# A change to a kernel

A Trainium2 kernel in raw Bass. Each change is traced through the code before it is run; then its result is given, and at the end why.

## The inputs

From the reference program:

~~~python
D_MODEL = 1024
BATCH = 1
SEQ = 512
DEPTH = 1
HEAD_DIM = 64
ATTN_HEADS = 8
ATTN_KV_HEADS = 2
ATTN_GROUP = ATTN_HEADS // ATTN_KV_HEADS
RET_HEADS = 8
ATTN_WIDTH = ATTN_HEADS * HEAD_DIM
KV_WIDTH = ATTN_KV_HEADS * HEAD_DIM
RET_WIDTH = RET_HEADS * HEAD_DIM
MIX_WIDTH = ATTN_WIDTH + RET_WIDTH
IN_PROJ = ATTN_WIDTH + 2 * KV_WIDTH + 4 * RET_WIDTH
WINDOW = 128
BLOCK = 128
RET_CHUNK = 128
ROPE_THETA = 10000.0
D_FF = -(-8 * D_MODEL // (3 * 256)) * 256
EPS = 1e-6
NEG_INF = -1e30
D_FF_2 = 2816
MLSTM_HEADS = 4
MLSTM_DQK = 128
MLSTM_DV = 256
MLSTM_CHUNK = 64
CONV_WIDTH = 4
FOX_HEADS = 16
FOX_DH = 64
FOX_BLOCK = 128
N_MOD = 9
MLSTM_QK = MLSTM_HEADS * MLSTM_DQK
MLSTM_V = MLSTM_HEADS * MLSTM_DV
FOX_W = FOX_HEADS * FOX_DH
MIX_SPLITS = (MLSTM_QK, MLSTM_QK, MLSTM_V, MLSTM_V, MLSTM_HEADS, MLSTM_HEADS, FOX_W, FOX_W, FOX_W, FOX_HEADS, D_MODEL, D_MODEL)
MIX_WIDTH_2 = 2 * MLSTM_QK + 2 * MLSTM_V + 2 * MLSTM_HEADS + 3 * FOX_W + FOX_HEADS + 2 * D_MODEL
def setup_inputs(seed=0):
    out = dict(first_inputs(seed))
    for name, value in second_inputs(seed + 1).items():
        if name != "x":
            out[name + "_2"] = value
    return out
def setup_inputs(seed=0):
    import zlib
    import numpy as np
    out = dict(_drawn_inputs(seed))
    spreads = {}
    factors = {'attn_norm_w': 2.814,
     'q_norm_w': 8.0,
     'k_norm_w': 8.0,
     'attn_sink': 8.0,
     'ret_norm_w': 6.735,
     'ffn_norm_w': 4.19,
     'b_ada_2': 4.579,
     'ffn1_norm_g_2': 8.0,
     'mix_norm_g_2': 8.0,
     'conv_b_2': 64.0,
     'mlstm_norm_g_2': 64.0,
     'fox_q_norm_g_2': 8.0,
     'fox_k_norm_g_2': 8.0,
     'ffn2_norm_g_2': 8.0,
     'conv_w_2': 8.0}
    for name, (base, spread) in spreads.items():
        noise = np.random.default_rng([zlib.crc32(name.encode()), seed]).standard_normal(out[name].shape)
        drawn = base * np.exp(spread * noise) if base else spread * noise
        out[name] = __import__('jax').numpy.asarray(drawn.astype(out[name].dtype))
    for name, factor in factors.items():
        out[name] = (out[name] * factor).astype(out[name].dtype)
    return out
~~~

## The kernel

This version passes the check below. Parts that the changes do not touch are left out, as marked.

~~~python
from contextlib import ExitStack
import numpy as np
import concourse.bass as bass
from concourse import mybir
F32 = mybir.dt.float32
F32R = mybir.dt.float32r
BF16 = mybir.dt.bfloat16
ALU = mybir.AluOpType
ACT = mybir.ActivationFunctionType
AX = mybir.AxisListType
P = 128
S = 512
D = 1024
KC = D // P
NB = S // P
DH = 64
FF = 2816
FC = FF // P
HALF = FC // 2
WC = KC * P
DC = HALF * P
EPS = 1e-6
NEG = -1e30
AH = 8
RH = 8
MH = 4
# ... lines 27 to 35 left out
SLAB = {}
TILE = {}
# ... lines 38 to 41 left out
    SLAB[_name], TILE[_name] = _n, _q
# ... lines 43 to 46 left out
for _name, _count in (("attn_norm", KC), ("ffn_norm", KC), ("ffn1_norm", KC), ("mix_norm", KC), ("ffn2_norm", KC),
                      ("q_norm", 1), ("k_norm", 1), ("ret_norm", RH // 2), ("sink", AH), ("decay_f", RH),
                      ("decay_b", RH), ("b_ada", NMOD * KC), ("b_gates", 1), ("b_mlstm", 6 * MH),
                      ("conv_w", 2 * MH * CONV), ("conv_b", 2 * MH), ("mlstm_norm", 2 * MH), ("b_fox", 24),
                      ("fox_q", FH // 2), ("fox_k", FH // 2), ("b_merge", 16), ("sel", MH), ("selp", FH // 2)):
    COL[_name] = _c
    _c += _count
# ... lines 54 to 60 stand in the diff
        def sb(name, shape, dt=F32, scope=ctx):
            return scope.enter_context(nc.sbuf_tensor(name, shape, dt))
        sems = {}
        def sem(name):
            if name not in sems:
                sems[name] = ctx.enter_context(nc.semaphore(name))
            return sems[name]
        def primed(count):
            return count + 1
        h = sb("h", [P, KC * S])
        xh = sb("xh", [P, KC, S], F32R)
        xl = sb("xl", [P, KC, S], F32R)
        raw = sb("raw", [P, 2, DC])
        whi = sb("whi", [P, 2, DC], F32R)
        wlo = sb("wlo", [P, 2, DC], F32R)
# ... lines 76 to 89 left out
        tmp = (sqn[:, 0, :], sqn[:, 1, :], ssum[:])
# ... lines 91 to 102 left out
        crow = sb("crow", [P, D], F32, ffs)
# ... lines 104 to 122 left out
        qall = sb("qall", [P, AH // 2, S], F32, abs_)
# ... lines 124 to 135 left out
        kf = sb("kf", [P, S], F32, abs_)
# ... lines 137 to 143 left out
        mls = ExitStack()
        ghi = sb("ghi", [P, KC * 96], F32R, mls)
        glo = sb("glo", [P, KC * 96], F32R, mls)
        zg = sb("zg", [96, S], F32, mls)
        zt = sb("zt", [96, S], F32, mls)
# ... lines 149 to 154 stand in the diff
        msm = sb("msm", [96, S], BF16, mls)
        arow = sb("arow", [MH, S], F32, mls)
        acol = sb("acol", [P, NB * MH], F32, mls)
        qz = sb("qz", [P, 2, S + CONV - 1], F32, mls)
# ... lines 159 to 205 left out
        QT = 1 + AH // 2
        def keys(b):
            return max(0, b - 1), min(NB - 1, b + 1)
        def halves(e):
            return slice(e * DH, e * DH + DH), slice(DH - e * DH, P - e * DH)
        def window(k):
            lo, hi = keys(k // 2)
# ... lines 213 to 224 stand in the diff
            return ("gates", 1) if r == 3 else ("mm_done", SLAB[FIRST[r]] + 2)
        block = ctx.enter_context(nc.Block())
        @block.sync
        def _(sp):
            for name in PRIMED:
                sp.sem_inc(sem(name), 1)
            def load(n, s, src, width):
                if not isinstance(n, int) or n >= 2:
                    sp.wait_ge(sem("w_lo"), primed(n - 1))
# ... lines 234 to 236 left out
            def load_wide(i, per, n0, k):
                n = n0 - downs_before(n0) + k
                src = w_in[n] if i is None else w_in[bass.ds(i * per + n, 1)].rearrange("a p n -> (a p) n")
# ... lines 240 to 269 left out
                    sp.dma_start(crow[:], c_in).then_inc(sem("c_in"), 16)
# ... lines 271 to 302 left out
        def _(pool):
            def low_loop(n0, count, width):
                with pool.Fori(0, count // 2) as i:
                    for s in range(2):
# ... lines 307 to 337 stand in the diff
        def _(pe):
            def slab(n, s, b, uses, ih, il, chunks, first=True, last=True, ready=None, part=None):
                lo, hi = part or (0, len(chunks))
                if lo == 0:
                    pe.wait_ge(sem("w_lo"), primed(n + 1))
                if lo == 0 and first:
# ... lines 344 to 353 stand in the diff
                        mm = nc.tensor.matmul(proj[b][:], w[:, s, W], v[:, k, :], start=first and j == 0 and a == 0,
                                              stop=last and j == len(chunks) - 1 and a == 2, skip_group_check=True)
                if hi == len(chunks):
                    mm.then_inc(sem("mm_done"), 1)
            def wide(name, i, per, s, ready=None, ih=xh, il=xl, part=None):
                slab(i * per + (SLAB[name] + s), s % 2, s % 2, i * (per // 2) + (TILE[name] + s) // 2, ih, il,
                     range(KC), ready=ready, part=part)
# ... lines 361 to 370 left out
                        pe.wait_ge(sem("z_lo"), primed(KC * r + k + 1))
# ... lines 372 to 389 left out
                pe.wait_ge(sem("w_lo"), primed(SLAB[FIRST[r]] + s + 1))
                unscaled(r, lambda k: whi[:, s, k * P:(k + 1) * P], lambda k: wlo[:, s, k * P:(k + 1) * P], dst, at, j, "mm_done")
            def down(run):
                with pe.Fori(0, KC // 2) as i:
                    for s in range(2):
                        for f in range(2):
                            n = i * 4 + (SLAB[f"down{run}"] + 2 * s + f)
                            slab(n, f, s, i + (TILE[f"down{run}"] + s) // 2, acth, actl,
                                 range(f * HALF, f * HALF + HALF), first=f == 0, last=f == 1,
                                 ready=("act_lo", run * FC))
# ... lines 400 to 444 left out
                        pe.wait_ge(sem("y_lo"), primed(t * 2 - 1))
# ... lines 446 to 454 left out
                pe.wait_ge(sem(f"evac{j}"), primed(t * 2 + (TILE["ret"] // 2 + 1)))
# ... lines 456 to 465 left out
            def ret_scores():
                for b in range(NB):
                    for e in range(2):
                        H, B = slice(e * DH, e * DH + DH), slice(b * P, (b + 1) * P)
# ... lines 470 to 481 left out
            def ret_inner(t):
                pe.wait_ge(sem("ret_decayed"), t * 2 + 2)
                for b in range(NB):
                    for e in range(2):
                        H, B = slice(e * DH, e * DH + DH), slice(b * P, (b + 1) * P)
                        nc.tensor.matmul(bank[4][H, B], rvtok[:, b, H], prob[:, e, B], start=b == 0, stop=False, skip_group_check=True)
            def ret_cross(t):
# ... lines 489 to 491 left out
                for c in range(NB):
                    for e in range(2):
                        H, C = slice(e * DH, e * DH + DH), slice(c * P, (c + 1) * P)
                        at = 1 + e * NB * DH + c
# ... lines 496 to 499 left out
                pe.wait_ge(sem("y_lo"), primed(t * 2 + 1))
                pe.wait_ge(sem("ret_sq"), t + 1)
                nc.tensor.matmul(bank[7][:], blk[:], rsq[:], start=True, stop=True).then_inc(sem("ret_ss"), 1)
            def mixing_step(t, more=True):
                for b in range(NB):
# ... lines 505 to 508 left out
                    if b == 1:
                        wide("ret", t, 4, 1, part=(0, 3))
# ... lines 511 to 518 stand in the diff
                        for j, lo, hi in RET_BESIDE[b]:
                            wide("ret", t, 4, j, part=(lo, hi))
# ... lines 521 to 525 left out
                pe.wait_ge(sem("evac0"), primed(t * 2 + (TILE["ret"] // 2 + 2)))
# ... lines 527 to 534 left out
            for p in range(N_ATT):
# ... lines 536 to 541 left out
                wide("att", 0, 2, p, part=(0, KC // 2))
                if p == 1:
                    pe.wait_ge(sem("const_ready"), 1)
                sums_and_turn(p - 1)
# ... lines 546 to 551 stand in the diff
                mixing_step(t)
            mixing_step(AH // 2 - 1, more=False)
            for s, lo, hi in ((0, 0, 2), (0, 2, KC - 1), (1, 0, KC // 2), (0, KC - 1, KC), (1, KC // 2, KC)):
                if (s, lo) == (0, 2):
                    ret_sum(AH // 2 - 1)
                wide("out", 0, 2, s, ready=("y_lo", 0), ih=yh, il=yl, part=(lo, hi))
            with pe.Fori(0, N_OUT // 2 - 1) as i:
                for s in range(2):
                    wide("out", i, 2, s + 2, ih=yh, il=yl)
# ... lines 561 to 567 stand in the diff
                for s in range(2, 4):
                    ff_slab(run, 0, s)
                with pe.Fori(0, FC // 2 - 1) as i:
# ... lines 571 to 578 left out
            unscaled(3, lambda k: ghi[:, k * 96:(k + 1) * 96], lambda k: glo[:, k * 96:(k + 1) * 96], bank[4][0:96, :], 2, 1, "gates",
                     rows=96)
# ... lines 581 to 594 left out
            def mlstm_head(hd):
                head = sel[:, bass.ds(hd, 1), :].rearrange("p a n -> p (a n)")
                for s in range(2, 5):
                    wide("mlstm", hd, 6, s)
                for j in range(2):
                    pe.wait_ge(sem(f"evac{j}"), primed(hd * 3 + (TILE["mlstm"] // 2 + 2)))
                    transpose_values(mvT[:, j, :], bank[2 + j], "m_turned")
                wide("mlstm", hd, 6, 5, part=(0, KC // 2))
                pe.wait_ge(sem("sel_ready"), MH)
                pe.wait_ge(sem("m_rows"), 6)
                nc.tensor.matmul(bank[4][:], head, msM[:], start=True, stop=True).then_inc(sem("m_bcast"), 1)
                nc.tensor.matmul(bank[5][:], head, msm[:], start=True, stop=True).then_inc(sem("m_bcast"), 1)
                for b in range(NB):
                    tr = nc.tensor.transpose(bank[6][:, b * MH:(b + 1) * MH], arow[:, b * P:(b + 1) * P], ident[0:MH, 0:MH])
                tr.then_inc(sem("m_acol"), 1)
                wide("mlstm", hd, 6, 5, part=(KC // 2, KC))
                pe.wait_ge(sem("m_qk"), primed(hd * 2 + 2))
                pe.wait_ge(sem("m_v"), hd * 2 + 2)
                mlstm_scores(hd, 0)
                mlstm_scores(hd, 1)
                pe.wait_ge(sem("m_acols"), hd + 1)
                for b in range(NB):
                    mlstm_values(hd, b)
                    if b + 2 < NB:
                        mlstm_scores(hd, b + 2)
                wide("mlstm", hd, 6, 6)
                wide("mlstm", hd, 6, 7, part=(0, 6))
                pe.wait_ge(sem("m_sq"), hd + 1)
# ... lines 623 to 629 stand in the diff
            def fox_scores(t, tt, b):
# ... lines 631 to 635 left out
                for e in range(2):
                    H = slice(e * DH, e * DH + DH)
                    nc.tensor.matmul(bank[2 + e][:, 0:W], fq[H, tt, b * P:W], fk[H, tt, 0:W], start=True, stop=False,
                                     skip_group_check=True)
                for e in range(2):
                    H = slice(e * DH, e * DH + DH)
# ... lines 642 to 653 left out
            def fox_values(t, b):
# ... lines 655 to 657 left out
                    pe.wait_ge(sem("yb_lo"), primed(t))
                for j in range(b + 1):
                    for e in range(2):
                        H = slice(e * DH, e * DH + DH)
# ... lines 662 to 720 left out
        def _(act):
            def split(i, per, n0, k, width):
                s = (n0 + k) % 2
                act.wait_ge(sem(f"raw_in{s}"), i * (8 * per) + ((n0 + k) // 2 * 16 + 16))
                if not isinstance(i, int) or i * per + n0 + k >= 2:
                    act.wait_ge(sem("mm_done"), i * per + (n0 + k - 1))
                nc.scalar.activation(whi[:, s, 0:width], raw[:, s, 0:width], ACT.Copy).then_inc(sem("w_hi"), 1)
# ... lines 728 to 753 left out
            def norm(r, shift=None, splits={}):
                act.wait_ge(sem("norm_sum"), primed(r + 1))
                inverse_root("norm", r, bank[6][:], rstd[:], D)
                for c in range(KC):
                    if c in splits:
                        split(0, 2, SLAB[FIRST[r]] + 2, splits[c], WC)
                    name, count = chunk_free(r, c)
                    act.wait_ge(sem("x_scaled"), KC * (r - 1) + c + 1)
                    act.wait_ge(sem(name), count)
                    if shift is None:
# ... lines 764 to 775 stand in the diff
                return c1("attn_norm", m)
            act.wait_ge(sem("cols_in"), 16)
            split(0, 2, 0, 0, WC)
# ... lines 779 to 817 left out
            def ret_query_decays(t):
                for d in range(2):
                    at = (t * 2 + d) * P
                    nc.scalar.activation(xi[:, at:at + P], rel[:, (2 + d) * P:(3 + d) * P], ACT.Exp,
                                         scale=lgp[:, d * 4 + t:d * 4 + t + 1]).then_inc(sem("ret_consts"), 1)
            def ret_key_decays():
                for d in range(2):
                    H = slice(d * DH, d * DH + DH)
# ... lines 826 to 900 left out
            def ff_step(run, i0):
                def step(i, ahead):
                    for jj in range(2):
# ... lines 904 to 908 left out
                        act.wait_ge(sem("evac1"), primed(i * 2 + (TILE[f"ff{run}"] // 2 + 2 * i0 + jj + 1)))
                        nc.scalar.activation(chunk(acth, j), aprod[:, jj, :], ACT.Copy).then_inc(sem("act_hi"), 1)
                return step
            def ff_first(run):
                n = SLAB[f"ff{run}"]
                act.wait_ge(sem("evac0"), primed(TILE[f"ff{run}"] // 2 + 1))
                if run > 0:
                    act.wait_ge(sem("z_bias"), (0, 1, 5)[run])
# ... lines 917 to 935 stand in the diff
                    act.preload_act_table_set("natural_log_exp_and_others")
# ... lines 937 to 942 left out
            norm(1, splits=FF_SPLITS)
            ff_steps(0, "down0")
            steps("down0", 4, N_DOWN // 4, down_step(2, "down0", scale_of(2)), "ff1")
# ... lines 946 to 952 stand in the diff
            nc.scalar.activation(zi[:], zt[64:64 + MH, :], ACT.Identity, bias=fb[64:64 + MH, 2:3]).then_inc(sem("gates_out"), 1)
            act.wait_ge(sem("g_abs"), 1)
# ... lines 955 to 965 stand in the diff
                nc.scalar.activation(qz[:, j, CONV - 1:], proj[j][:], ACT.Identity,
                                     bias=c1("b_mlstm", i * 6 + s)).then_inc(sem(f"evac{j}"), 1)
                split(i, 6, SLAB["mlstm"], s + 2, WC)
            def mlstm_weight(hd, b):
                act.wait_ge(sem("m_weighted"), primed(hd * NB + max(b - 1, 0)))
                a = acol[:, bass.ds(hd + b * MH, 1)]
# ... lines 972 to 978 stand in the diff
                    act.wait_ge(sem("m_turned"), primed(hd * 2))
# ... lines 980 to 985 stand in the diff
                    act.wait_ge(sem("m_values"), primed(hd * NB))
                    nc.scalar.activation(qk[:, j, :], cv[:, j, :], ACT.Silu).then_inc(sem("m_qk"), 1)
# ... lines 988 to 990 left out
                nc.scalar.activation(so[:, 0, :], proj[0][:], ACT.Identity,
                                     bias=c1("b_mlstm", hd * 6 + 4)).then_inc(sem("evac0"), 1)
# ... lines 993 to 1010 left out
                nc.scalar.activation(so[:, 1, :], proj[1][:], ACT.Identity,
                                     bias=c1("b_mlstm", hd * 6 + 5)).then_inc(sem("evac1"), 1)
# ... lines 1013 to 1033 left out
                for j in range(2):
                    act.wait_ge(sem("m_gated"), primed(hd * 2 + (j + 1)))
                    nc.scalar.activation(chunk(yah, hd * 2 + j), hn[:, j, :], ACT.Copy).then_inc(sem("m_yhi"), 1)
            def fox_tile(p, i, s, j, later=False):
                matmuls(i * 6 + (SLAB["fox"] + s + 1))
                act.wait_ge(sem("f_qk"), primed(p * 2))
                bias = c1("b_fox", i * 6 + s)
                nc.scalar.activation(fsq[:, j, :], proj[s % 2][:], ACT.Square, bias=bias)
                nc.scalar.activation(fraw[:, j, :], proj[s % 2][:], ACT.Identity, bias=bias).then_inc(sem(f"evac{s % 2}"), 1)
                if not later:
# ... lines 1044 to 1054 stand in the diff
                W = (k // 2 + 1) * P
                act.wait_ge(sem("negmax"), t * 8 + (UA + k + 1))
# ... lines 1057 to 1065 left out
            def fox_values(i, s):
                matmuls(i * 6 + (SLAB["fox"] + s + 1))
                nc.scalar.activation(fvraw[:], proj[s % 2][:], ACT.Identity,
                                     bias=c1("b_fox", i * 6 + s)).then_inc(sem(f"evac{s % 2}"), 1)
# ... lines 1070 to 1074 left out
            def merge_tile(j):
# ... lines 1076 to 1078 left out
                else:
                    nc.scalar.activation(sg[:, j // 2, :], proj[0][:], ACT.Identity,
                                         bias=c1("b_merge", j // 2)).then_inc(sem("evac0"), 1)
# ... lines 1082 to 1126 left out
            def merge_step(i, ahead):
                n = SLAB["merge"] + 4
                for j in range(2):
                    matmuls(i * 4 + (n + 2 * j + 1))
                    act.wait_ge(sem("evac1"), primed(i * 2 + (TILE["merge"] // 2 + j + 1)))
                    nc.scalar.activation(sg[:, j, :], proj[0][:], ACT.Sigmoid,
                                         bias=c1("b_merge", i * 2 + (j + 2))).then_inc(sem("evac0"), 1)
# ... lines 1134 to 1150 left out
        def _(dve):
# ... lines 1152 to 1162 left out
            def z_low(r, m, weight):
                dve.wait_ge(sem("z_hi"), m + (KC * r + 1))
                V.scalar_tensor_tensor(chunk(xl, m), chunk(h, m), weight(m), chunk(xh, m).bitcast(F32), ALU.mult,
                                       ALU.subtract).then_inc(sem("z_lo"), 1)
# ... lines 1167 to 1197 stand in the diff
            dve.wait_ge(sem("cols_in"), 16)
            for c in range(KC):
# ... lines 1200 to 1208 left out
            def att_scaled(p):
                matmuls(p + 1)
                if p == 0:
                    dve.wait_ge(sem("norm_rstd"), 1)
                if p > 1:
                    dve.wait_ge(sem("rope_raw"), p - 1)
                V.tensor_tensor(pT[:, p % 2, :] if p < QT else vraw[:], proj[p % 2][:], rstd[:], ALU.mult).then_inc(sem(f"evac{p % 2}"), 1)
# ... lines 1216 to 1227 left out
            def normed_rope(p, dst):
                for part in range(2):
                    rope_part(p, p % 2, 6, part)
                dve.wait_ge(sem("rope_part"), p * 2 + 2)
                V.tensor_tensor(rt[:, 0, :], rt[:, 0, :], rt[:, 1, :], ALU.add).then_inc(sem("rope_sum"), 1)
                dve.wait_ge(sem("rope_sum"), p + 1)
                dve.wait_ge(sem("rope_rstd"), p + 1)
                V.tensor_tensor(dst, rt[:, 0, :], rr[:], ALU.mult).then_inc(sem("rope_out"), 1)
# ... lines 1236 to 1264 left out
            def ret_decayed(t, e):
                dve.wait_ge(sem("ret_scores"), t * 2 + (e + 1))
                D = band[:, e * P:(e + 1) * P].unsqueeze(1).to_broadcast([P, NB, P])
# ... lines 1268 to 1295 left out
            def ret_decay_logs(t):
# ... lines 1297 to 1300 left out
                for e in range(2):
                    at = slice(e * NB * DH, (e + 1) * NB * DH)
                    V.tensor_scalar(gpat[:, at], rel[:, 4 * P + 2 + at.start:4 * P + 2 + at.stop], gam[:, bass.ds(t * 2 + e, 1)], None,
                                    ALU.mult).then_inc(sem("ret_g"), 1)
                for e in range(2):
# ... lines 1306 to 1316 stand in the diff
                V.tensor_tensor(chunk(yl, t * 2 + 1), ry[:], chunk(yh, t * 2 + 1).bitcast(F32),
                                ALU.subtract).then_inc(sem("y_lo"), 1)
            def mixing_step(t, more=True, tail=True):
                for b in range(NB):
                    if b > 0:
# ... lines 1322 to 1335 stand in the diff
                        ret_tile(t, 1)
                ret_queries(t)
# ... lines 1338 to 1345 left out
                V.tensor_tensor(chunk(yl, t * 2), bank[7][:], chunk(yh, t * 2).bitcast(F32), ALU.subtract).then_inc(sem("y_lo"), 1)
# ... lines 1347 to 1354 left out
            for e in range(2):
                H = slice(e * DH, e * DH + DH)
                V.tensor_copy(lgp[H, :].rearrange("p (d t) -> p d t", d=2), lg[H, :].rearrange("p (d t e) -> p d t e", d=2, e=2)[:, :, :, e]
                              ).then_inc(sem("lgp"), 1)
            for p in range(QT):
                if p == QT - 1:
# ... lines 1361 to 1372 stand in the diff
            dve.wait_ge(sem("rel_in"), 16)
            dve.wait_ge(sem("ret_consts"), 12)
            mixing_step(0, tail=False)
# ... lines 1376 to 1381 stand in the diff
                    return lambda m: c1("ffn_norm", m)
                return lambda m: scl[:, bass.ds(m + (r - 2) * KC, 1)] if not isinstance(m, int) else scl[:, m + (r - 2) * KC:m + (r - 2) * KC + 1]
            def add_tile(name, per, r, gate, i, s, last=False):
                m = i * 2 + s
                matmuls(i * (2 * per) + (SLAB[name] + per * (s + 1)))
                V.scalar_tensor_tensor(chunk(h, m), proj[s][:], gate(m), chunk(h, m), ALU.mult,
                                       ALU.add).then_inc(sem(f"evac{s}"), 1)
# ... lines 1389 to 1435 left out
            def ff_beside_ada(run, i, r0, i0):
                for jj in range(2):
                    if i0 or jj:
# ... lines 1439 to 1444 stand in the diff
            def modulations(r0, r1, v0, v1):
                at = slice(3 * r0 * KC, 3 * r1 * KC)
                V.tensor_tensor(modc[:, at], modc[:, at], col[:, COL["b_ada"] + at.start:COL["b_ada"] + at.stop],
                                ALU.add).then_inc(sem("mod"), 1)
# ... lines 1449 to 1456 left out
                for r in range(r0, r1):
                    sh = modc[:, 3 * r * KC:(3 * r + 1) * KC]
                    V.tensor_copy(shs[:, r, :, 0], sh).then_inc(sem("shift_hi"), 1)
                    dve.wait_ge(sem("shift_hi"), r + 1)
                    V.tensor_tensor(shs[:, r, :, 1], sh, shs[:, r, :, 0].bitcast(F32), ALU.subtract).then_inc(sem("shifts"), 1)
# ... lines 1462 to 1468 stand in the diff
            with dve.Fori(0, FC // 2 - ADA0) as i:
# ... lines 1470 to 1498 left out
            def gates_scaled():
# ... lines 1500 to 1504 left out
                V.tensor_tensor(fb[R, 2:3], fb[R, 2:3], c1("b_gates", rows=R), ALU.add).then_inc(sem("g_bias"), 1)
# ... lines 1506 to 1509 left out
            dve.wait_ge(sem("evac0"), primed(TILE["mlstm"] // 2 + 1))
            V.tensor_scalar(qz[:, 0, CONV - 1:], qz[:, 0, CONV - 1:], fb[:, 3:4], c1("b_mlstm"), ALU.add,
                            ALU.add).then_inc(sem("m_first"), 1)
# ... lines 1513 to 1518 stand in the diff
            V.scalar_tensor_tensor(lf[:], zg[0:48, :], 0.0, zt[0:48, :], ALU.min, ALU.subtract).then_inc(sem("log_f"), 1)
# ... lines 1520 to 1548 stand in the diff
                    dve.wait_ge(sem("m_qk"), primed(hd * 2))
                    cw = lambda tap: c1("conv_w", hd * (2 * CONV) + (j * CONV + tap))
                    V.tensor_scalar(cv[:, j, :], qz[:, j, 0:S], cw(0), c1("conv_b", hd * 2 + j), ALU.mult,
                                    ALU.add).then_inc(sem("m_tap"), 1)
                    for tap in range(1, CONV):
                        dve.wait_ge(sem("m_tap"), hd * (2 * (CONV - 1)) + (j * (CONV - 1) + tap))
                        V.scalar_tensor_tensor(cv[:, j, :], qz[:, j, tap:tap + S], cw(tap), cv[:, j, :], ALU.mult,
                                               ALU.add).then_inc(sem("m_tap" if tap < CONV - 1 else "m_conv"), 1)
            def mlstm_head(hd, more=True):
                dve.wait_ge(sem("m_nM"), hd + 1)
                for b in range(NB):
                    ins = V.tensor_tensor(nMd[:, b * P:(b + 1) * P], nM[:, b * P:(b + 1) * P], ge[:], ALU.add)
                ins.then_inc(sem("m_nMd"), 1)
                for b in range(NB):
                    W = S - b * P
                    dve.wait_ge(sem("m_D"), hd * NB + (b + 1))
                    dve.wait_ge(sem("m_scores"), hd * NB + (b + 1))
                    dve.wait_ge(sem("m_values"), primed(hd * NB + max(b - 1, 0)))
                    V.scalar_tensor_tensor(sT[:, b % 2, 0:W], bank[2 + b % 2][:, 0:W], DQK ** -0.5, Dm[:, b % 2, 0:W], ALU.mult,
                                           ALU.mult).then_inc(sem("m_weighted"), 1)
                dve.wait_ge(sem("m_values"), primed(hd * NB + NB))
                dve.wait_ge(sem("m_emm"), hd + 1)
                dve.wait_ge(sem("m_y"), primed(hd * 2))
                V.tensor_scalar(mxr[:, 0, :], bank[7][:], -1.0, None, ALU.mult).then_inc(sem("m_den"), 1)
                dve.wait_ge(sem("m_den"), hd * 4 + 1)
                V.tensor_tensor(mxr[:, 0, :], mxr[:, 0, :], bank[7][:], ALU.max).then_inc(sem("m_den"), 1)
                dve.wait_ge(sem("m_den"), hd * 4 + 2)
                V.tensor_tensor(mxr[:, 0, :], mxr[:, 0, :], emm[:], ALU.max).then_inc(sem("m_den"), 1)
                dve.wait_ge(sem("m_den"), hd * 4 + 3)
                V.reciprocal(mxr[:, 1, :], mxr[:, 0, :]).then_inc(sem("m_den"), 1)
                dve.wait_ge(sem("m_den"), hd * 4 + 4)
                for j in range(2):
                    V.tensor_tensor(hm[:, j, :], bank[5 + j][:], mxr[:, 1, :], ALU.mult).then_inc(sem("m_out"), 1)
                dve.wait_ge(sem("m_rstd"), hd + 1)
                for j in range(2):
                    V.scalar_tensor_tensor(hn[:, j, :], hm[:, j, :], c1("mlstm_norm", hd * 2 + j), hrs[:], ALU.mult,
                                           ALU.mult).then_inc(sem("m_normed"), 1)
                dve.wait_ge(sem("m_sig"), hd * 2 + 2)
                dve.wait_ge(sem("m_normed"), primed(hd * 2 + 2))
                for j in range(2):
                    V.tensor_tensor(hn[:, j, :], hn[:, j, :], so[:, j, :], ALU.mult).then_inc(sem("m_gated"), 1)
                if more:
                    convolve(hd + 1)
                for j in range(2):
                    dve.wait_ge(sem("m_yhi"), hd * 2 + (j + 1))
                    V.tensor_tensor(chunk(yal, hd * 2 + j), hn[:, j, :], chunk(yah, hd * 2 + j).bitcast(F32),
                                    ALU.subtract).then_inc(sem("m_y"), 1)
# ... lines 1596 to 1641 left out
                V.tensor_tensor(chunk(ybl, t), bank[7][:], chunk(ybh, t).bitcast(F32), ALU.subtract).then_inc(sem("yb_lo"), 1)
# ... lines 1643 to 1726 left out
    ret = [tile(w_in, slice(r0 + j * RW + t * P, r0 + j * RW + (t + 1) * P)) for t in range(RH // 2) for j in range(4)]
# ... lines 1728 to 1747 left out
    for at, c in gate_rows:
# ... lines 1749 to 1778 left out
~~~

## The check

Each version is built for the chip and then run in the instruction-level simulator with its race detector on. The run must end, and the outputs must be finite and agree with the reference within bounds. A version can fail by a data race, a semaphore race, a deadlock, NaN or inf, wrong values, a read of memory that it has not written, or a refusal by the build. The simulator fills memory that was never written with NaN and refuses most reads of bytes that still belong to an earlier tile.

## Change 1, to the kernel above

~~~diff
--- before.py
+++ after.py
@@ -54,7 +54,7 @@
 NCOL = _c
 PRIMED = ("act_lo", "ada_acc", "evac0", "evac1", "f_qk", "m_conv", "m_nMd", "m_out", "m_qk", "m_turned", "m_values",
           "m_weighted", "m_gated", "m_normed", "m_y", "mg", "mg_lo", "norm_sum", "probs_scaled", "rope_out", "row_split", "ssum",
-          "w_lo", "x_lo0", "x_lo1", "y_lo", "yb_lo", "z_lo")
+          "w_lo", "x_lo", "y_lo", "yb_lo", "z_lo")
 def build(nc, x_in, cols_in, const_in, rel_in, w_in, wd_in, ada_in, c_in, gates_in, out):
     ctx = ExitStack()
     with ctx:
@@ -149,6 +149,7 @@
         zi = sb("zi", [MH, S], F32, mls)
         zrow = sb("zrow", [48, S], F32, mls)
         lf = sb("lf", [48, S], F32, mls)
+        mf = sb("mf", [36, S], F32, mls)
         cs = sb("cs", [48, S], F32, mls)
         gsp = sb("gsp", [48, 3, S], BF16, mls)
         msM = sb("msM", [96, S], BF16, mls)
@@ -213,12 +214,6 @@
             return (hi - lo + 1) * P
         FIRST = {1: "ff0", 2: "ff1", 3: "mlstm", 4: "ff2"}
         NORM = (1, 2, 4)
-        POOL_LOW = (1, 3)
-        def lows_done(r, k):
-            if k in POOL_LOW:
-                return "x_lo1", primed((r - 1) * len(POOL_LOW) + POOL_LOW.index(k) + 1)
-            mine = [c for c in range(KC) if c not in POOL_LOW]
-            return "x_lo0", primed((r - 1) * len(mine) + mine.index(k) + 1)
         def chunk_free(r, c):
             if c < KC - 1:
                 return "z_used", (r - 1) * (KC - 1) + c + 1
@@ -307,31 +302,27 @@
                         pool.wait_ge(sem("w_hi"), i * 2 + (n0 + s + 1))
                         nc.gpsimd.tensor_tensor(wlo[:, s, 0:width], raw[:, s, 0:width], whi[:, s, 0:width].bitcast(F32),
                                                 ALU.subtract).then_inc(sem("w_lo"), 1)
-            def low(n, s):
-                pool.wait_ge(sem("w_hi"), n + 1)
-                nc.gpsimd.tensor_tensor(wlo[:, s, 0:WC], raw[:, s, 0:WC], whi[:, s, 0:WC].bitcast(F32),
-                                        ALU.subtract).then_inc(sem("w_lo"), 1)
-            def norm_low(r, c):
-                pool.wait_ge(sem("x_hi"), KC * (r - 1) + c + 1)
-                nc.gpsimd.tensor_tensor(xl[:, c, :], tmp[c % 3], xh[:, c, :].bitcast(F32), ALU.subtract).then_inc(sem("x_lo1"), 1)
-            def norm_lows(r):
-                n = SLAB[FIRST[r]] + 2
-                norm_low(r, 1)
-                low(n, 0)
-                norm_low(r, 3)
-                low(n + 1, 1)
+            def after_norm(r):
+                n = SLAB[FIRST[r]]
+                if r == 3:
+                    pool.wait_ge(sem("w_lo"), primed(n + 3))
+                    pool.wait_ge(sem("w_hi"), n + 4)
+                    nc.gpsimd.tensor_tensor(wlo[:, 1, 0:WC], raw[:, 1, 0:WC], whi[:, 1, 0:WC].bitcast(F32),
+                                            ALU.subtract).then_inc(sem("w_lo"), 1)
+                else:
+                    pool.wait_ge(sem("w_lo"), primed(n + 4))
             low_loop(0, SLAB["ff0"] + 2, WC)
-            norm_lows(1)
+            after_norm(1)
             low_loop(SLAB["ff0"] + 4, N_FF - 4, WC)
             low_loop(SLAB["down0"], N_DOWN, DC)
             low_loop(SLAB["ff1"], 2, WC)
-            norm_lows(2)
+            after_norm(2)
             low_loop(SLAB["ff1"] + 4, N_FF - 4, WC)
             low_loop(SLAB["down1"], N_DOWN, DC)
             low_loop(SLAB["mlstm"], 2, WC)
-            norm_lows(3)
+            after_norm(3)
             low_loop(SLAB["mlstm"] + 4, SLAB["ff2"] + 2 - SLAB["mlstm"] - 4, WC)
-            norm_lows(4)
+            after_norm(4)
             low_loop(SLAB["ff2"] + 4, N_FF - 4, WC)
             low_loop(SLAB["down2"], N_DOWN, DC)
         @block.tensor
@@ -344,10 +335,7 @@
                     pe.wait_ge(sem(f"evac{b}"), primed(uses))
                 for j in range(lo, hi):
                     k = chunks[j]
-                    if ready and ready[0] == "x_lo":
-                        name, count = lows_done(ready[1], k)
-                        pe.wait_ge(sem(name), count)
-                    elif ready:
+                    if ready:
                         pe.wait_ge(sem(ready[0]), primed(ready[1] + k + 1))
                     W = slice(j * P, j * P + P)
                     for a, (w, v) in enumerate(((whi, ih), (whi, il), (wlo, ih))):
@@ -511,8 +499,8 @@
                         ret_turn(t, 0)
                         wide("ret", t, 4, 1, part=(3, 6))
                     elif b == 0:
-                        wide("ret", t, 4, 0, part=(0, 4))
                         if t > 0:
+                            wide("ret", t, 4, 0, part=(0, 4))
                             ret_sum(t - 1)
                         wide("ret", t, 4, 0, part=(4, KC))
                     else:
@@ -546,6 +534,7 @@
                 if p == N_ATT - 1:
                     win_scores(0, 0)
                 wide("att", 0, 2, p, part=(KC // 2, KC))
+            wide("ret", 0, 4, 0, part=(0, 4))
             pe.wait_ge(sem("evac1"), primed(N_ATT // 2))
             transpose_values(vraw, bank[4], "vT")
             for t in range(AH // 2 - 1):
@@ -561,7 +550,7 @@
             def ff_slab(run, i, s):
                 n = SLAB[f"ff{run}"] + s
                 uses = (TILE[f"ff{run}"] + s) // 2 - (1 if s < 4 else 0)
-                slab(i * 4 + n, s % 2, s % 2, i * 2 + uses, xh, xl, range(KC), ready=("x_lo", NORM[run]) if s == 2 else None)
+                slab(i * 4 + n, s % 2, s % 2, i * 2 + uses, xh, xl, range(KC), ready=("x_lo", KC * (NORM[run] - 1)) if s == 2 else None)
             def ff_tiles(run):
                 for j in range(2):
                     unscaled_slab(NORM[run], j, bank[2 + j][:], 2 * j, j)
@@ -623,7 +612,7 @@
                 nc.tensor.matmul(bank[4][:], ones[:], hsq[:, 0, :], start=True, stop=False)
                 nc.tensor.matmul(bank[4][:], ones[:], hsq[:, 1, :], start=False, stop=True).then_inc(sem("m_ss"), 1)
                 wide("mlstm", hd, 6, 7, part=(6, KC))
-            slab(SLAB["mlstm"] + 1, 1, 1, (TILE["mlstm"] + 1) // 2, xh, xl, range(KC), ready=("x_lo", 3))
+            slab(SLAB["mlstm"] + 1, 1, 1, (TILE["mlstm"] + 1) // 2, xh, xl, range(KC), ready=("x_lo", KC * 2))
             with pe.Fori(0, MH) as hd:
                 mlstm_head(hd)
             UA = AH * NB
@@ -764,12 +753,7 @@
                         nc.scalar.activation(xh[:, c, :], tmp[c % 3], ACT.Copy).then_inc(sem("x_hi"), 1)
                         continue
                     sh = modc[:, shift * KC + c:shift * KC + c + 1]
-                    if c in POOL_LOW:
-                        nc.scalar.activation(tmp[c % 3], tmp[c % 3], ACT.Identity, bias=sh).then_inc(sem("x_shifted"), 1)
-                        act.wait_ge(sem("x_shifted"), (r - 2) * len(POOL_LOW) + POOL_LOW.index(c) + 1)
-                        nc.scalar.activation(xh[:, c, :], tmp[c % 3], ACT.Copy).then_inc(sem("x_hi"), 1)
-                    else:
-                        nc.scalar.activation(xh[:, c, :], tmp[c % 3], ACT.Identity, bias=sh).then_inc(sem("x_hi"), 1)
+                    nc.scalar.activation(xh[:, c, :], tmp[c % 3], ACT.Identity, bias=sh).then_inc(sem("x_hi"), 1)
             act.preload_act_table_set("natural_log_exp_and_others")
             act.wait_ge(sem("ones"), 1)
             def attn_weight(m):
@@ -917,19 +901,19 @@
                     nc.scalar.activation(gsil[:, 0, :], aprod[:, 1, :], ACT.Silu, bias=fb[:, 0:1]).then_inc(sem("ff_sil"), 1)
                 else:
                     nc.scalar.activation(gsil[:, 0, :], aprod[:, 1, :], ACT.Silu).then_inc(sem("ff_sil"), 1)
+                if run == 0:
+                    act.wait_ge(sem("c_in"), 16)
+                    nc.scalar.activation(crow[:], crow[:], ACT.Silu).then_inc(sem("c_silu"), 1)
                 act.wait_ge(sem("ff_first"), run + 1)
                 nc.scalar.activation(chunk(acth, 0), aprod[:, 0, :], ACT.Copy).then_inc(sem("act_hi"), 1)
                 matmuls(n + 3)
+                split(0, 4, n + 2, 2, WC)
                 nc.scalar.activation(gsil[:, 1, :], proj[0][:], ACT.Silu).then_inc(sem("evac0"), 1)
-                for k in range(2, 4):
-                    split(0, 4, n + 2, k, WC)
+                split(0, 4, n + 2, 3, WC)
                 act.wait_ge(sem("evac1"), primed(TILE[f"ff{run}"] // 2 + 2))
                 nc.scalar.activation(chunk(acth, 1), aprod[:, 1, :], ACT.Copy).then_inc(sem("act_hi"), 1)
             def ff_steps(run, after):
                 act.preload_act_table(ACT.Silu)
-                if run == 0:
-                    act.wait_ge(sem("c_in"), 16)
-                    nc.scalar.activation(crow[:], crow[:], ACT.Silu).then_inc(sem("c_silu"), 1)
                 ff_first(run)
                 steps(f"ff{run}", 4, FC // 2 - 1, ff_step(run, 1), after, i0=1)
                 if run < 2:
@@ -946,7 +930,7 @@
             norm(2, shift=0, splits=FF_SPLITS)
             ff_steps(1, "down1")
             steps("down1", 4, N_DOWN // 4, down_step(3, "down1", scale_of(3)), "mlstm")
-            norm(3, shift=3, splits={0: 0})
+            norm(3, shift=3, splits={2: 0})
             act.wait_ge(sem("g_scaled"), 1)
             act.wait_ge(sem("g_bias"), 1)
             nc.scalar.activation(zg[:], zt[:], ACT.Identity, bias=fb[0:96, 2:3]).then_inc(sem("gates_out"), 1)
@@ -955,11 +939,9 @@
             nc.scalar.activation(zt[0:48, :], zt[0:48, :], ACT.Exp, scale=-1.0).then_inc(sem("g_exp"), 1)
             act.wait_ge(sem("g_exp"), 1)
             nc.scalar.activation(zt[0:48, :], zt[0:48, :], ACT.Ln, bias=ones[0:48, 0:1]).then_inc(sem("g_ln"), 1)
-            def place_rows(which, dst, rows, done):
-                act.wait_ge(sem("row_split"), primed(3 * which + 3))
+            def place_rows(dst, at):
                 for j in range(3):
-                    n = rows.stop - rows.start
-                    nc.scalar.activation(dst[32 * j:32 * j + n, :], gsp[rows, j, :], ACT.Copy).then_inc(sem(done), 1)
+                    nc.scalar.activation(dst[32 * j:32 * j + MH, :], gsp[at:at + MH, j, :], ACT.Copy).then_inc(sem("m_rows"), 1)
             def conv_tile(hd, j, i, s):
                 matmuls(i * 6 + (SLAB["mlstm"] + s + 1))
                 act.wait_ge(sem("m_conv"), primed(hd * 2))
@@ -972,7 +954,7 @@
                 if b < NB - 1:
                     nc.scalar.activation(Dm[:, b % 2, P:S - b * P], nM[:, (b + 1) * P:S], ACT.Exp, bias=a)
                 nc.scalar.activation(Dm[:, b % 2, 0:P], nMd[:, b * P:(b + 1) * P], ACT.Exp, bias=a).then_inc(sem("m_D"), 1)
-            def mlstm_head(hd, more=True):
+            def mlstm_head(hd, more=True, first=False):
                 n = SLAB["mlstm"]
                 for j in range(2):
                     matmuls(hd * 6 + (n + j + 3))
@@ -980,6 +962,11 @@
                     nc.scalar.activation(mvT[:, j, :], proj[j][:], ACT.Identity,
                                          bias=c1("b_mlstm", hd * 6 + (j + 2))).then_inc(sem(f"evac{j}"), 1)
                     split(hd, 6, n, j + 4, WC)
+                if first:
+                    act.wait_ge(sem("rows_clear"), 3)
+                    act.wait_ge(sem("row_split"), primed(3))
+                    place_rows(msM, 0)
+                    place_rows(msm, 32)
                 act.preload_act_table(ACT.Silu)
                 for j in range(2):
                     act.wait_ge(sem("m_conv"), primed(hd * 2 + (j + 1)))
@@ -1044,11 +1031,9 @@
                     split(i, 6, SLAB["fox"], s + 2, WC)
             act.wait_ge(sem("pads"), 1)
             conv_tile(0, 1, 0, 1)
-            act.wait_ge(sem("rows_clear"), 3)
-            place_rows(0, msM, slice(0, MH), "m_rows")
-            place_rows(1, msm, slice(0, MH), "m_rows")
-            with act.Fori(0, MH - 1) as hd:
-                mlstm_head(hd)
+            mlstm_head(0, first=True)
+            with act.Fori(0, MH - 2) as i:
+                mlstm_head(i + 1)
             mlstm_head(MH - 1, more=False)
             UA = AH * NB
             def fox_exps(t, k):
@@ -1167,31 +1152,34 @@
             def norm(r, weight, shift=None, beside=None):
                 def scaled(c):
                     if c >= 3:
-                        name, count = lows_done(r, c - 3)
-                        dve.wait_ge(sem(name), count)
+                        dve.wait_ge(sem("x_lo"), primed(KC * (r - 1) + c - 2))
                     V.scalar_tensor_tensor(tmp[c % 3], chunk(h, c), weight(c), rstd[:], ALU.mult,
                                            ALU.mult).then_inc(sem("x_scaled"), 1)
                 def low(c):
                     dve.wait_ge(sem("x_hi"), KC * (r - 1) + c + 1)
                     sh = 0.0 if shift is None else modc[:, shift * KC + c:shift * KC + c + 1]
                     V.scalar_tensor_tensor(xl[:, c, :], tmp[c % 3], sh, xh[:, c, :].bitcast(F32), ALU.add,
-                                           ALU.subtract).then_inc(sem("x_lo0"), 1)
+                                           ALU.subtract).then_inc(sem("x_lo"), 1)
+                def weight_low(s):
+                    n = SLAB[FIRST[r]] + 2 + s
+                    dve.wait_ge(sem("w_hi"), n + 1)
+                    V.tensor_tensor(wlo[:, s, 0:WC], raw[:, s, 0:WC], whi[:, s, 0:WC].bitcast(F32),
+                                    ALU.subtract).then_inc(sem("w_lo"), 1)
                 dve.wait_ge(sem("norm_rstd"), r + 1)
                 for c in range(3):
                     scaled(c)
-                low(0)
-                scaled(3)
-                scaled(4)
-                low(2)
-                scaled(5)
-                low(4)
-                if beside:
-                    beside()
-                scaled(6)
-                low(5)
-                scaled(7)
-                low(6)
-                low(7)
+                for c in range(KC):
+                    low(c)
+                    if c == 0 and r != 3:
+                        weight_low(0)
+                    if c == 3 and r == 3:
+                        beside()
+                    if c == 5 and r == 3:
+                        weight_low(0)
+                    if c + 3 < KC:
+                        scaled(c + 3)
+                if r != 3:
+                    weight_low(1)
             V.memset(epsc[:], EPS)
             V.memset(ones[:], 1.0).then_inc(sem("ones"), 1)
             clear_sum(0)
@@ -1306,11 +1294,12 @@
                     dve.wait_ge(sem("decay_log"), t * 4 + 2)
                     V.scalar_tensor_tensor(bands[e], rel[:, P:2 * P], lg[:, bass.ds(t * 2 + (RH + e), 1)], bands[e], ALU.mult,
                                            ALU.add).then_inc(sem("decay_log"), 1)
-            def ret_out(t):
+            def ret_gated(t):
                 dve.wait_ge(sem("ret_rstd"), t + 1)
                 V.tensor_tensor(ry[:], bank[4][:], rr[:], ALU.mult).then_inc(sem("ret_normed"), 1)
                 dve.wait_ge(sem("ret_normed"), t + 1)
                 V.scalar_tensor_tensor(ry[:], ry[:], c1("ret_norm", t), rsil[:], ALU.mult, ALU.mult).then_inc(sem("ret_y"), 1)
+            def ret_out(t):
                 dve.wait_ge(sem("ret_y"), t + 1)
                 V.tensor_copy(chunk(yh, t * 2 + 1), ry[:]).then_inc(sem("ret_y_hi"), 1)
                 dve.wait_ge(sem("ret_y_hi"), t + 1)
@@ -1322,14 +1311,16 @@
                         win_scale(t, 2 * b)
                         win_scale(t, 2 * b + 1)
                     if b == 1:
+                        if tail:
+                            ret_gated(t - 1)
                         ret_tile(t, 0)
                     if b + 1 < NB:
                         win_maxima(t, 2 * b + 2)
                         win_maxima(t, 2 * b + 3)
                     if b == 0:
                         ret_decay_logs(t)
-                        if tail:
-                            ret_out(t - 1)
+                    if b == 1 and tail:
+                        ret_out(t - 1)
                     if b == 2:
                         for part in range(3):
                             ret_rope(t, 0, part)
@@ -1361,12 +1352,10 @@
                     win_maxima(0, 0)
                     win_maxima(0, 1)
                     win_scale(0, 0)
+                normed_rope(p, qall[:, p - 1, :] if p else kf[:])
+                att_scaled(p + 1)
                 if p == QT - 1:
-                    att_scaled(p + 1)
                     win_scale(0, 1)
-                normed_rope(p, qall[:, p - 1, :] if p else kf[:])
-                if p < QT - 1:
-                    att_scaled(p + 1)
             V.memset(rst[:], 0.0).then_inc(sem("ret_pads"), 1)
             V.memset(qx[0:DH, :, 0:P], 0.0).then_inc(sem("ret_pads"), 1)
             V.memset(qx[DH:P, :, S - P:S], 0.0).then_inc(sem("ret_pads"), 1)
@@ -1376,6 +1365,7 @@
             with dve.Fori(0, AH // 2 - 2) as i:
                 mixing_step(i + 1)
             mixing_step(AH // 2 - 1, more=False)
+            ret_gated(AH // 2 - 1)
             ret_out(AH // 2 - 1)
             def scale_of(r):
                 if r == 1:
@@ -1439,6 +1429,8 @@
                         ff_product(run, i, i0, jj)
                     else:
                         ff_first(run)
+                        if run == 0:
+                            dve.wait_ge(sem("c_silu"), 1)
                     ada_part(i, r0, 2 * jj)
                     ff_low(run, i, i0, jj)
                     ada_part(i, r0, 2 * jj + 1)
@@ -1462,7 +1454,6 @@
                 dve.wait_ge(sem("mod_cols"), v1)
             add_tiles("out", 1, 1, lambda m: 1.0)
             norm(1, lambda c: c1("ffn_norm", c))
-            dve.wait_ge(sem("c_silu"), 1)
             ff_beside_ada(0, 0, 0, 0)
             with dve.Fori(0, ADA0 - 1) as i:
                 ff_beside_ada(0, i, 4, 1)
@@ -1513,6 +1504,7 @@
             dve.wait_ge(sem("gates_out"), 2)
             V.scalar_tensor_tensor(zt[0:48, :], zg[0:48, :], -1.0, zg[0:48, :], ALU.mult, ALU.max).then_inc(sem("g_abs"), 1)
             V.memset(zrow[:], 0.0).then_inc(sem("zeros"), 1)
+            V.memset(mf[:], 0.0)
             for t_ in (msM[:], msm[:], fsp[:].bitcast(F32)):
                 V.memset(t_, 0.0).then_inc(sem("rows_clear"), 1)
             dve.wait_ge(sem("g_ln"), 1)
@@ -1520,29 +1512,25 @@
             dve.wait_ge(sem("zeros"), 1)
             dve.wait_ge(sem("log_f"), 1)
             V.tensor_tensor_scan(cs[:], zrow[:], lf[:], 0.0, ALU.add, ALU.add).then_inc(sem("cum_f"), 1)
-            def split_rows(which, rows, src):
-                rest = [src, zt[rows, :], zg[rows, :]]
-                for j in range(3):
-                    V.tensor_copy(gsp[rows, j, :], rest[j]).then_inc(sem("row_split"), 1)
-                    if j < 2:
-                        dve.wait_ge(sem("row_split"), primed(3 * which + j + 1))
-                        V.tensor_tensor(rest[j + 1], rest[j], gsp[rows, j, :], ALU.subtract).then_inc(sem("row_rest"), 1)
-                        dve.wait_ge(sem("row_rest"), 2 * which + j + 1)
-            H4 = slice(0, MH)
+            H4, F4 = slice(0, MH), slice(32, 32 + MH)
             dve.wait_ge(sem("cum_f"), 1)
             V.tensor_tensor(arow[:], zi[:], cs[H4, :], ALU.subtract).then_inc(sem("arow"), 1)
             dve.wait_ge(sem("arow"), 1)
-            mrow, frow = lf[H4, :], zi[:]
-            V.tensor_tensor_scan(mrow, arow[:], arow[:], 0.0, ALU.max, ALU.max).then_inc(sem("mrow"), 1)
+            V.tensor_tensor_scan(mf[H4, :], arow[:], arow[:], 0.0, ALU.max, ALU.max).then_inc(sem("mrow"), 1)
             dve.wait_ge(sem("mrow"), 1)
-            split_rows(0, H4, mrow)
-            V.tensor_tensor(frow, cs[H4, :], mrow, ALU.add).then_inc(sem("frow"), 1)
+            V.tensor_tensor(mf[F4, :], cs[H4, :], mf[H4, :], ALU.add).then_inc(sem("frow"), 1)
+            dve.wait_ge(sem("frow"), 1)
+            R36 = slice(0, 32 + MH)
+            rest = [mf[R36, :], zt[R36, :], zg[R36, :]]
+            for j in range(3):
+                V.tensor_copy(gsp[R36, j, :], rest[j]).then_inc(sem("row_split"), 1)
+                if j < 2:
+                    dve.wait_ge(sem("row_split"), primed(j + 1))
+                    V.tensor_tensor(rest[j + 1], rest[j], gsp[R36, j, :], ALU.subtract).then_inc(sem("row_rest"), 1)
+                    dve.wait_ge(sem("row_rest"), j + 1)
             for g in range(MH):
                 V.tensor_scalar(sel[:, g, :], ones[0:96, :], c1("sel", g, rows=slice(0, 96)), None,
                                 ALU.mult).then_inc(sem("sel_ready"), 1)
-            dve.wait_ge(sem("frow"), 1)
-            dve.wait_ge(sem("m_rows"), 3)
-            split_rows(1, H4, frow)
             def convolve(hd):
                 for j in range(2):
                     dve.wait_ge(sem(f"evac{j}"), primed(hd * 3 + (TILE["mlstm"] // 2 + 1)))
~~~

### Trace

1. Hunks in order.
   - PRIMED: `x_lo0`/`x_lo1` become `x_lo`.
   - New SBUF tile `mf` [36, S] F32.
   - `lows_done` and `POOL_LOW` go.
   - Pool: `norm_lows` becomes `after_norm`. Only r=3 still has one weight subtraction there; otherwise it is a wait on `w_lo`.
   - PE `slab`: `ready` is a plain semaphore and base.
   - PE mixing: for t=0 the first part of ret slab 0 moves ahead of the loop.
   - `ff_slab` and mlstm slab 1 wait on `x_lo` with bases KC*(r-1) and KC*2.
   - ACT `norm`: no `x_shifted` step.
   - ACT: the `crow` silu moves into `ff_first`, one split moves, norm(3) splits become {2: 0}.
   - `place_rows` copies from `gsp` rows 0 or 32; ACT head 0 is peeled with `first=True`.
   - DVE `norm`: all `xl` chunks, plus `weight_low` writing `wlo` and incrementing `w_lo`.
   - DVE: `ret_gated` splits off `ret_out`, the rope order changes, the `c_silu` wait moves, and row splitting is merged over 36 rows of `mf`.

2. Does `x_lo` count correctly? DVE is the only incrementer after priming, 8 per norm. `scaled(c)` waits for primed(8(r-1)+c-2): for r=1, c=3 that is primed(1), chunk 0 done, so tmp[0] is free. For c=7 it is primed(5), chunk 4 done, tmp[1]. PE waits for primed(8(r-1)+k+1), with r=3 base 16 and r=4 base 24. These agree. For shifted norms ACT writes tmp+sh rounded to `xh`, and `low` computes tmp+sh-xh, so the removed `x_shifted` leaves no reader behind.

3. Can DVE norm deadlock on the weights? For r≠3, `weight_low(0)` follows `low(0)` and needs w_hi ≥ n+3. ACT gives that at the first FF_SPLITS key. The table is in a left-out line, so this cannot be settled further; a key up to 3 only needs chunks already scaled. For r=3 the split is at c=2, before the x_scaled wait of chunk 2, and DVE needs it after `low(5)`. No cycle is visible.

4. `w_lo` now has two incrementing engines. Is every Pool increment ordered before the DVE one? Take r=1, 2, 4 with n = SLAB[FIRST[r]]. Pool's loop ends with slab n+1, total primed(n+2). DVE's `low(0)` waits for `x_hi`, which ACT gives after `z_used` for chunk 0. There is one `z_used` per chunk except the last, and it frees `xh`, so it must follow that chunk's products in the second unscaled slab, before which PE executes `pe.wait_ge(sem("w_lo"), primed(SLAB[FIRST[r]] + s + 1))` with s=1, that is primed(n+2). So Pool's increment for n+1 happened before DVE's. Afterwards Pool waits for primed(n+4) before going on. Ordered.

5. Now r=3, n = SLAB["mlstm"]. Here the second unscaled product is the gates, from `ghi`/`glo`, not slab n+1. `chunk_free` confirms it with `("gates", 1) if r == 3`. PE takes slab n+1 only later: `slab(SLAB["mlstm"] + 1, 1, 1, ..., ready=("x_lo", KC * 2))`, whose first wait is w_lo ≥ primed(n+2). Pool's `low_loop(SLAB["mlstm"], 2, WC)` increments for n and n+1, waiting for w_hi n+1 and n+2.

6. What precedes DVE's increment for n+2? `weight_low(0)` waits for w_hi ≥ n+3. ACT's split of n+2 waits for raw_in0 and mm_done ≥ n+1. The latter is slab n, for which PE waited for w_lo ≥ primed(n+1). The load of n+2 waits for w_lo ≥ primed(n+1) as well (`primed(n - 1)` for its own number). ACT split n+1 earlier in its order, but nothing there waits for Pool to consume it. `x_hi` of chunks 0 to 5 passes through the gates product, which reads no `wlo` slab. So on the printed lines, Pool's subtraction for n+1 is not ordered before DVE's increment.

7. Values: let w_lo stand at primed(n+1). PE's wait for primed(n+2) can be met by Pool's increment for n+1 or by DVE's for n+2. The load of n+3 waits for the same value before overwriting raw slot 1, which Pool reads for n+1. In the replaced code Pool made all these increments in its own order. Pool's new wait for primed(n+3) orders Pool's n+3 work behind DVE, not n+1 before DVE. `beside()` is in left-out lines; its visible role is gate scaling. This wait has two possible suppliers.

8. ff_first: ACT performs crow silu and increments `c_silu`, then waits for `ff_first`; DVE increments `ff_first` before waiting for `c_silu`. No cycle. The early split n+4 waits for mm_done n+3, already met by `matmuls(n + 3)`. The second waits for n+4, slab n+3 on bank 1, which does not need the evac0 just issued.

9. ret slab 0 for t=0: parts (0,4) before the loop and (4,8) in `mixing_step(0)` accumulate in proj[0]. Its evac0 wait is for the tile p=4, scaled before p=5 on DVE. `normed_rope(4)` now precedes `att_scaled(5)`; it needs sums that PE issues after the first half of p=5, whose bank wait is for tile 3's release, not for `att_scaled(5)`. Closed.

10. ret_gated(t-1) reads bank 4 later, in b=1. Its PE overwriters' waits are partly left out. The printed y_lo count primed(2t-1) belongs to attention of t-1, made earlier, and primed(2t+1) follows both increments in step t, so neither creates a cycle.

11. `mf`: the memset fills all 36 rows. The scan writes 0:4, the add writes 32:36, and rows 4:32 stay zero. The copy waits for `frow`, a later instruction of the same engine. The add's inputs both start at partition 0. The three `row_split` increments match primed(3). `zt[0:36]` is rewritten after g_ln, and rows 64:68 are untouched. `place_rows` makes 3+3 = 6 `m_rows`, what PE awaits. `zi` keeps its value. `mf` adds 2 KiB per partition in the `mls` scope, and no total can be formed.

12. ACT heads: 0, then i+1 for i=0,1, then 3. Four heads, counts unchanged. `place_rows` comes after the value splits that PE needs to reach its m_rows wait, so no cycle.

13. Weighing: most hunks close. The open point is certain in the ordering graph of the printed lines: at norm 3, `w_lo` gets an increment from DVE unordered with Pool's increment for slab n+1, while PE and the loader wait for primed(n+2). The likely forecast is a semaphore race. Doubt remains through the left-out gate lines.

Verdict before the run: it fails with a semaphore race (chance of passing: 42 in 100).

### Result

The version failed with a semaphore race.

~~~text
SemaphoreRace: DVE (I-8444) increments semaphore 122:w_lo from 153 to 154 and is not ordered after SP (I-9553)'s wait for it >= 153, which can be met by Pool (I-594) (incremented it to 153) and also by this update: on hardware the wait may pass after either.
~~~

## Trying a fix

Step 6 found this, and step 7 the consequence. SP's wait for 153 is the load of slab n+3; Pool's increment to 153 is slab n+1; DVE's 153 to 154 is `weight_low(0)` at r=3. DVE must wait for `primed(n)`, with its local n, before incrementing.

~~~diff
--- before.py
+++ after.py
@@ -1163,4 +1163,5 @@
                 def weight_low(s):
                     n = SLAB[FIRST[r]] + 2 + s
+                    dve.wait_ge(sem("w_lo"), primed(n))
                     dve.wait_ge(sem("w_hi"), n + 1)
                     V.tensor_tensor(wlo[:, s, 0:WC], raw[:, s, 0:WC], whi[:, s, 0:WC].bitcast(F32),
~~~

With the wait, DVE's increment follows every Pool increment that the waits for 153 count, so only Pool can meet them. Pool's subtraction for slab n+1 needs only a split made before norm 3, so no cycle appears. For the other norms the wait repeats an order already held through PE, or DVE's own earlier increment. No space or count changes. The main risk is a second fault in the heads or mixing, hidden until now. Chance of passing: 77 in 100.

The patched version passed the check.

The run confirms that the added wait removes the reported race and brings no deadlock or second fault in the simulator; the patched version was not run on a chip. It cures the fault. DVE gives up running ahead of Pool's subtraction for slab n+1 in norm 3. By step 4, the same wait inside an `r == 3` branch should also do; that form was not run. Placing the race in norm 3, and that slab's split before it, leans on left-out lines.

## Why change 1 failed

The rule, from the message: an update that can also meet a wait must be ordered after that wait, or after the increment which the wait counted. Before the change, Pool made all these increments in its own order, and that protected the lines.

A chip could be harmed: on the printed lines, an early pass lets SP overwrite `raw` slot 1 under Pool, and lets PE read stale `wlo`. The Trainium skill ("Trainium Architecture — The Big Picture") says that engines synchronise only through semaphores.

The trace in hindsight. Steps 5 to 7 decided it, and they hold. The result settles that DVE's increment is unordered; it also shows that the left-out gate lines (`beside()`) supply no order, the doubt of step 13. Steps 3, 8 and 10 leaned on left-out lines; the patched version keeps those hunks and passed, so in the simulator they hold. Step 4's order through `z_used` also rests partly on unseen PE lines. The patched version puts the wait in the other norms too, so its pass does not test that order alone.

To carry over. When work that increments a counting semaphore moves to a second engine, check for every round, the odd one included, that the new increment is ordered after each wait that it could also meet, or after the increments which that wait counts; waiting on a different semaphore for its data does not by itself give that order.
